# A change to a kernel

A Trainium2 kernel in raw Bass. Each change is traced through the code before it is run; then its result is given, and at the end why.

## The inputs

From the reference program:

~~~python
D_MODEL = 1024
BATCH = 1
SEQ = 512
DEPTH = 1
HEAD_DIM = 64
POOL_WIDTH = D_MODEL // 4
POOL_WINDOWS = (2, 4, 8, 16)
POOL_GROUPS = len(POOL_WINDOWS)
POOL_GROUP_DIM = POOL_WIDTH // POOL_GROUPS
ATTN_WIDTH = D_MODEL - POOL_WIDTH
ATTN_HEADS = ATTN_WIDTH // HEAD_DIM
DILATION_CFG = ((128, 1), (512, 4), (2048, 16))
N_DIL = len(DILATION_CFG)
HEADS_PER_DIL = ATTN_HEADS // N_DIL
ATTN_OUT_WIDTH = HEADS_PER_DIL * HEAD_DIM
IN_PROJ_WIDTH = POOL_WIDTH + 3 * ATTN_WIDTH
OUT_PROJ_WIDTH = POOL_WIDTH + ATTN_OUT_WIDTH
ROT_DIM = HEAD_DIM // 4
ROPE_THETA = 500000.0
D_FF = 11 * D_MODEL // 4
CONV_WIDTH = 3
BLOCK = 128
NORM_EPS = 1e-6
N_MOD = 6
MEM_LEN = 256
CONV_W = 512
ATT_HEADS = 8
ATT_DH = 64
ATT_W = ATT_HEADS * ATT_DH
MOBA_BLOCK = 256
MOBA_TOPK = 3
Q_CHUNK = 16
MEM_HEADS = 4
MEM_DH = 128
MEM_W = MEM_HEADS * MEM_DH
NUM_BUCKETS = 32
MAX_EXACT = NUM_BUCKETS // 2
MAX_DISTANCE = 1024
D_FF_2 = 2816
FFN_CONV_WIDTH = 3
N_BRANCHES = 3
RMS_EPS = 1e-6
NEG = -1e30
def setup_inputs(seed=0):
    out = dict(first_inputs(seed))
    for name, value in second_inputs(seed + 1).items():
        if name != "x":
            out[name + "_2"] = value
    return out
def setup_inputs(seed=0):
    import zlib
    import numpy as np
    out = dict(_drawn_inputs(seed))
    spreads = {}
    factors = {'b_pool': 3.358,
     'conv_b': 5.073,
     'g_mem_2': 8.0,
     'b_gate_2': 8.0,
     'ffn_conv_b_2': 7.692,
     'rel_bias_2': 8.0}
    for name, (base, spread) in spreads.items():
        noise = np.random.default_rng([zlib.crc32(name.encode()), seed]).standard_normal(out[name].shape)
        drawn = base * np.exp(spread * noise) if base else spread * noise
        out[name] = __import__('jax').numpy.asarray(drawn.astype(out[name].dtype))
    for name, factor in factors.items():
        out[name] = (out[name] * factor).astype(out[name].dtype)
    return out
~~~

## The kernel

This version passes the check below. Parts that the changes do not touch are left out, as marked.

~~~python
from contextlib import ExitStack
import concourse.bass as bass
from concourse import mybir
F32 = mybir.dt.float32
F32R = mybir.dt.float32r
I32 = mybir.dt.int32
ACT = mybir.ActivationFunctionType
ALU = mybir.AluOpType
X = mybir.AxisListType.X
P = 128
D = 1024
S = 512
# ... lines 13 to 22 left out
GH = 4
POOL_PAD = 16
WINDOWS = (2, 4, 8, 16)
HEADS2 = 8
MEM = 256
# ... lines 28 to 34 left out
C_FREQ, C_SEL, C_RC, C_RW, C_END = 384, 392, 648, 680, 810
# ... lines 36 to 80 left out
def build(nc, a, out):
    ctx = ExitStack()
    with ctx:
        def sb(name, shape, dt=F32):
            return ctx.enter_context(nc.sbuf_tensor(name, shape, dt))
        def sem(name):
            return ctx.enter_context(nc.semaphore(name))
# ... lines 88 to 92 left out
        small = sb("small", [P, 64])
        front = (nc.sbuf_base + 31) // 32 * 32
        tile_bytes = 4 * KD * S
        ctx.enter_context(nc.sbuf_tensor("front", [P, 3 * KD * S + 16], F32))
        xT = nc.alloc_sbuf_tensor_at("xT", [P, KD, S], F32, offset=front)
        hpH = nc.alloc_sbuf_tensor_at("hpH", [P, KD, S], F32R, offset=front)
        hH = nc.alloc_sbuf_tensor_at("hH", [P, KD, S], F32R, offset=front + tile_bytes)
        hpL = nc.alloc_sbuf_tensor_at("hpL", [P, KD, S], F32R, offset=front + tile_bytes)
        hL = nc.alloc_sbuf_tensor_at("hL", [P, KD, S], F32R, offset=front + 2 * tile_bytes)
        raw = sb("raw", [P, 2, KD, UC])
        WH = sb("WH", [P, 2, KD, UC], F32R)
        WL = sb("WL", [P, 2, KD, UC], F32R)
        base = (nc.sbuf_base + 31) // 32 * 32
        room = nc.sbuf_usable_end - base
        ctx.enter_context(nc.sbuf_tensor("arena", [P, (room - 64) // 4], F32))
        def at(name, shape, kib, dt=F32):
            free = 4
            for n in shape[1:]:
                free *= n
            assert kib * 1024 + free <= room - 64, (name, kib * 1024 + free, room)
            return nc.alloc_sbuf_tensor_at(name, shape, dt, offset=base + int(kib * 1024))
        sq = at("sq", [P, 2, S], 104.0625)
        nt = at("nt", [P, 2, S], 4)
        dl = at("dl", [P, 4, S], 8)
        posi = at("posi", [P, GROUPS * TT], 30, I32)
        posf = at("posf", [P, GROUPS * TT], 30.5)
        trig = at("trig", [P, 5, GROUPS * TT, 8], 31)
        u = at("u", [P, 2, POOL_PAD + S], 8)
        win = at("win", [P, 2, POOL_PAD + S], 12.5)
        qtok = at("qtok", [P, 2, TT, UC], 17)
        rope = at("rope", [P, 4, TT, GH, 8], 25)
        wpool = at("wpool", [P, 2, DH], 28)
        K = at("K", [P, C_END - P], 99.5)
        adap = at("adap", [P, 2, KD, ADA_W], 33)
        arow = at("arow", [1, 2, ADA_W], 65)
        adaw = at("adaw", [P, 3, ADA_K, ADA_W], 69)
        acc = at("acc", [P, 2, ADA_W], 93)
        md = at("md", [P, len(TILES1), 2, GH], 28.5)
        qT = at("qT", [P, 6, S], 33)
        kT = at("kT", [P, 6, S], 45)
        V1 = at("V1", [P, TT, GROUPS, UC], 57)
        S1 = at("S1", [P, 2, 2, 2, 2 * P], 69)
        PT1 = at("PT1", [P, 2, 2, GH * P], 77)
        oT = at("oT", [P, 6, S], 85)
        stats = at("stats", [GH, 2, GROUPS, S], 0)
        cosT = at("cosT", [P, GROUPS, TT, 8], 98)
        sinT = at("sinT", [P, GROUPS, TT, 8], 98.5)
        negm = at("negm", [P, len(TILES1), GH], 99)
        alpha = at("alpha", [GH, GROUPS, S], 17)
        amax = at("amax", [GH, 2, S], 23)
        comb = at("comb", [P, 3, S], 69)
        y1 = at("y1", [P, KD, S], 33)
        hidH = at("hidH", [P, KF, S], 0, F32R)
        hidL = at("hidL", [P, KF, S], 44, F32R)
        act = at("act", [P, 4, S], 88)
        yff = at("yff", [P, KD, S], 88)
        hot = at("hot", [BUCKETS, 2 * REL], 96)
        rel = at("rel", [BUCKETS, HEADS2], 101)
        rrow = at("rrow", [HEADS2, REL], 101.25)
        cc = at("cc", [P, 4, S + 2], 8)
        md2 = at("md2", [P, 3, len(TILES23)], 17)
        bufAH = at("bufAH", [P, 4, S], 20, F32R)
        bufAL = at("bufAL", [P, 4, S], 28, F32R)
        bufBH = at("bufBH", [P, 4, S], 36, F32R)
        bufBL = at("bufBL", [P, 4, S], 44, F32R)
        merged = at("merged", [P, KD, S], 52)
        mgH = at("mgH", [P, KD, S], 36, F32R)
        mgL = at("mgL", [P, KD, S], 88, F32R)
        sg = at("sg", [P, 2, S], 68)
        q2 = at("q2", [P, 4, S], 72)
        k2 = at("k2", [P, 4, S], 80)
        V2 = at("V2", [P, TT, HEADS2 * DH], 88)
        W0 = at("W0", [P, 4, S], 8)
# ... lines 166 to 171 stand in the diff
        qm = at("qm", [P, 4, S], 8)
        y2 = at("y2", [P, KD, S], 72)
        memH = bufAH[:].rearrange("p c (e m) -> p (c e) m", e=2)
        memL = bufAL[:].rearrange("p c (e m) -> p (c e) m", e=2)
        ps = ctx.enter_context(nc.psum_tensor("ps", [P, 8, 512], F32))
        scratch = nc.dram_tensor("bias_rows", (HEADS2, P, REL), F32, kind="Internal")
        ident = ident_t[:]
        def v(name, n=0, count=1):
            t, r, _ = VEC[name]
            if isinstance(n, int):
                return vec[:, t, r + n:r + n + count]
            return vec[:, t, bass.ds(n + r, count)]
        k_loaded = sem("k_loaded")
        vec_loaded = sem("vec_loaded")
        x_loaded = sem("x_loaded")
        pos_loaded = sem("pos_loaded")
        wpool_loaded = sem("wpool_loaded")
        raw_loaded = [sem("raw_loaded0"), sem("raw_loaded1")]
        ada_loaded = [sem(f"ada_loaded{i}") for i in range(3)]
        adap_loaded = [sem(f"adap_loaded{i}") for i in range(4)]
        ident_loaded = sem("ident_loaded")
        row_summed = sem("row_summed")
        row_copied = sem("row_copied")
        row_turned = sem("row_turned")
        ada_used = sem("ada_used")
        ada_summed = sem("ada_summed")
        ada_turned = sem("ada_turned")
        hi_done = sem("hi_done")
        lo_done = sem("lo_done")
        pe_seg = sem("pe_seg")
        banks_read = [sem("banks_read0"), sem("banks_read1")]
        ones_ready = sem("ones_ready")
        x_back = sem("x_back")
        silu_exp = sem("silu_exp")
        cact_ready = sem("cact_ready")
        angle_ready = sem("angle_ready")
        trig_ready = sem("trig_ready")
        mod_summed = sem("mod_summed")
        mod_ready = sem("mod_ready")
        sq_ready = sem("sq_ready")
        ss_added = sem("ss_added")
        var_ready = sem("var_ready")
        std_ready = sem("std_ready")
        diag_ready = sem("diag_ready")
        rstd_ready = sem("rstd_ready")
        scaled = sem("scaled")
        h_hi = sem("h_hi")
        h_lo = [sem("h_lo_dve"), sem("h_lo_pool")]
        shifted = sem("shifted")
        spread_hi = sem("spread_hi")
        spread_lo = [sem("spread_lo_dve"), sem("spread_lo_act"), sem("spread_lo_pool")]
        delta_ready = sem("delta_ready")
        x_added = [sem("x_added_pool"), sem("x_added_dve")]
        rope_done = sem("rope_done")
        turned = sem("turned")
        turn_read = sem("turn_read")
        s_done = sem("s_done")
        s_read = sem("s_read")
        negm_ready = sem("negm_ready")
        exp_done = sem("exp_done")
        pt_done = sem("pt_done")
        pt_read = sem("pt_read")
        pv_done = sem("pv_done")
        pv_read = sem("pv_read")
        pool_mixed = sem("pool_mixed")
        pool_done = sem("pool_done")
        pool_val = sem("pool_val")
        cat_hi = sem("cat_hi")
        cat_lo = sem("cat_lo")
        gap_ready = sem("gap_ready")
        gap_exp = sem("gap_exp")
        alpha_ready = sem("alpha_ready")
        alpha_spread = sem("alpha_spread")
        attn_ready = sem("attn_ready")
        seeded = sem("seeded")
        gate_conv = sem("gate_conv")
        val_conv = sem("val_conv")
        gelu_done = sem("gelu_done")
        hid_ready = sem("hid_ready")
        hid_hi = sem("hid_hi")
        hid_lo = sem("hid_lo")
        hot_loaded = sem("hot_loaded")
        rel_done = sem("rel_done")
        rrow_ready = sem("rrow_ready")
        rrow_stored = sem("rrow_stored")
        bias_loaded = sem("bias_loaded")
        pads_zero = sem("pads_zero")
        conv_y = sem("conv_y")
        conv_hi = sem("conv_hi")
        conv_lo = sem("conv_lo")
        s2_done = sem("s2_done")
# ... lines 263 to 269 stand in the diff
        o2_hi = sem("o2_hi")
        o2_lo = sem("o2_lo")
        merged_ready = sem("merged_ready")
        m_hi = sem("m_hi")
        m_lo = sem("m_lo")
        mem_loaded = sem("mem_loaded")
        out_stored = sem("out_stored")
        act_own = sem("act_own")
        dve_own = sem("dve_own")
        pool_own = sem("pool_own")
        def unit(w, n, nk):
            return w[:, n, :].rearrange("p (k n) -> p k n", n=UC), nk
        def unit_source(d):
            if d < D_OUT:
                return unit(a["w_in"], d, KD)
            if d < D_UP1:
                return unit(a["w_out"], d - D_OUT, 4)
            if D_DOWN1 <= d < D_IN2 or d >= D_DOWN2:
                w, r = (a["w_down"], d - D_DOWN1) if d < D_IN2 else (a["w_down_2"], d - D_DOWN2)
                g, q = r // 4, r % 4
                part = w[:, g, UC * DOWN_K0[q]:UC * (DOWN_K0[q] + DOWN_K[q])]
                return part.rearrange("p (k n) -> p k n", n=UC), DOWN_K[q]
            if D_UP1 <= d < D_DOWN1 or D_UP2 <= d < D_DOWN2:
                w, r = (a["w_up"], d - D_UP1) if d < D_IN2 else (a["w_up_2"], d - D_UP2)
                return unit(w, r, KD)
            if d < D_BR0:
                return unit(a["w_in_2"], d - D_IN2, KD)
            if D_KV <= d < D_KV + 4:
                return unit(a["w_mem_kv_2"], d - D_KV, KD)
            if D_KV + 4 <= d < D_BR1:
                return unit(a["w_in_2"], 12 + d - D_KV - 4, KD)
            if d < D_OUT2:
                br, d0, w = next((i, x, y) for i, x, y in (
                    (2, D_BR2, a["w_mem_out_2"]), (1, D_BR1, a["w_attn_out_2"]), (0, D_BR0, a["w_conv_out_2"])) if d >= x)
                j, r = (d - d0) // 2, (d - d0) % 2
                if r == 0:
                    return unit(a["w_in_2"], 14 + 4 * br + j, KD)
                return unit(w, j, 4)
            return unit(a["w_out_2"], d - D_OUT2, KD)
        def split_chunks(d):
            if D_UP1 <= d < D_DOWN1 + 2 or D_UP2 <= d < D_DOWN2 + 2:
                return KD
            return unit_source(d)[1]
        def key_blocks(n):
            return sum(t[2] for t in TILES1[:n])
        def pairs_before(n):
            return sum(1 for t in TILES23[:n] if t[0] == "mem" or t[2] % 2 == 1)
        steps = [("start",), ("warm", 30), ("ada_row", 0), ("ada", 0), ("ada", 1)]
        steps += [("squares", N_PRE1, k) for k in range(KD)] + [("ada_turn", 0), ("row_turn", 0), ("ada_turn", 1)]
        steps += [("norm", N_PRE1), ("split", 0), ("ada_end", 0), ("apply", N_PRE1, 0, 4), ("ada_row", 1), ("seg", D_IN, 0, 0, 4)]
        steps += [("row_turn", 1), ("ada_end", 1), ("apply", N_PRE1, 4, KD), ("split", 1)]
        e = r = 0
        for d in range(D_IN, D_OUT):
            steps += [("seg", d, 0, 4 if d == D_IN else 0, KD)]
            if d >= 2 and (d - 1) % 3 in (1, 2):
                steps += [("rope", r)]
                r += 1
            if 0 < d <= ADA_REST:
                steps += [("ada_turn", ADA_FIRST + d - 1)]
            if d < ADA_REST:
                steps += [("ada", ADA_FIRST + d)]
            if d == D_IN:
                steps += [("trig",)]
            steps += [("seg", d, 1), ("evac_in", d)]
            if d == 3:
                steps += [("spread_lo",)]
            steps += [("split", d + 2)]
            if d < 3:
                steps += [("spread_hi", k) for k in range(3 * d, min(3 * d + 3, KD))]
            if d in (1, 2, 4, 5):
                steps += [("windows", d // 4, (d - 1) % 3, d + 2)]
            if d >= 2 and (d - 1) % 3 in (1, 2):
                steps += [("turn", e)]
                e += 1
# ... lines 344 to 459 left out
        def tile2(n):
            kind, i, h, nb = TILES23[n]
            return (kind, i, h, nb, h // 2, DH * (h % 2)) if kind == "self" else (kind, i, h, nb, h, 0)
# ... lines 463 to 511 left out
        def _(pool):
# ... lines 513 to 554 left out
            def windows(m, half, cut_before):
# ... lines 556 to 573 left out
                link(pool.tensor_tensor(t[r, 16:32], t[r, 16:32], rc, ALU.mult))
                pool.tensor_tensor(u[r, m, 16:32], t[r, 16:32], u[r, m, 16:32], ALU.subtract).then_inc(pool_mixed, 1)
                link(pool.tensor_scalar(t[r, 32:end], t[r, 32:end], K[r, C_RW + m:C_RW + m + 1], None, ALU.mult))
# ... lines 577 to 580 left out
        def _(sc):
# ... lines 582 to 793 left out
            def front2(n):
                kind, i, h, nb, _, _ = tile2(n)
                sc.wait_ge(negm2_ready, n + 1)
                if kind == "self":
                    t, scale = S2[:, n % 2, 0:P * nb], 1.0
                    src = t
                else:
                    t, scale = S2[:, n % 2, 0:P * nb], P ** -0.5
                    src = ps[:, 4 + n % 2, 0:P * nb]
                sc.activation(t, src, ACT.Exp, bias=md2[:, 0, n:n + 1], scale=scale,
                              accum_out=md2[:, 1, n:n + 1]).then_inc(exp2_done, 1)
            def mid2(n):
                nb = tile2(n)[3]
                sc.wait_ge(pt2_done, n + 1)
# ... lines 808 to 810 left out
            def back2(n):
                kind, i, h, _, c, row = tile2(n)
# ... lines 813 to 840 left out
        def _(ve):
# ... lines 842 to 846 left out
            def start():
# ... lines 848 to 852 left out
                ve.tensor_tensor(small[:, 32:40], small[:, 24:32], v("c", 0, 8), ALU.mult).then_inc(cact_ready, 1)
                link(ve.tensor_tensor(small[:, 16:18], v("b_pool", 0, 2), v("pool_scale", 0, 2), ALU.mult))
# ... lines 855 to 857 left out
            def trig_angles():
# ... lines 859 to 862 left out
                link(ve.tensor_tensor(trig[:, 0, :, :], posf[:].unsqueeze(2).broadcast_to([P, nb, 8]),
                                      K[:, C_FREQ:C_FREQ + 8].unsqueeze(1).broadcast_to([P, nb, 8]), ALU.mult))
# ... lines 865 to 867 left out
                for out_row, turns in ((2, 0.0), (3, 0.25)):
                    link(ve.tensor_scalar(trig[:, 1, :, :], trig[:, 0, :, :], 1.0 / TWO_PI, turns, ALU.mult, ALU.add))
# ... lines 870 to 872 left out
                    for c in (c1, c2, c3):
                        link(ve.scalar_tensor_tensor(out=trig[:, 4, :, :], in0=trig[:, 1, :, :], scalar=-c,
                                                     in1=prev, op0=ALU.mult, op1=ALU.add))
# ... lines 876 to 879 left out
            def ada(n):
# ... lines 881 to 885 left out
                for k in range(KD):
# ... lines 887 to 890 left out
                    if k == 0:
                        ins = ve.tensor_scalar(total, w, c, None, ALU.mult)
                    elif k < KD - 1:
                        ins = ve.scalar_tensor_tensor(out=total, in0=w, scalar=c, in1=total, op0=ALU.mult, op1=ALU.add)
                    else:
                        if n >= 2:
                            ve.wait_ge(ada_turned, n - 1)
                        ins = ve.scalar_tensor_tensor(out=acc[:, n % 2, :], in0=w, scalar=c, in1=total, op0=ALU.mult, op1=ALU.add)
# ... lines 899 to 904 left out
            def ada_end(part):
                if part < 2:
# ... lines 907 to 912 left out
                    ve.scalar_tensor_tensor(out=colA[:, 0, ks], in0=mod[:, 8 + 4 * part:12 + 4 * part], scalar=1.0,
                                            in1=v("g_pre_mix", 4 * part, 4), op0=ALU.add, op1=ALU.mult).then_inc(mod_ready, 1)
# ... lines 915 to 918 left out
                ve.tensor_tensor(colA[:, 1, :], mod[:, 16:24], v("g_post_mix", 0, 8), ALU.mult).then_inc(mod_ready, 1)
                ve.scalar_tensor_tensor(out=colA[:, 2, :], in0=mod[:, 32:40], scalar=1.0, in1=v("g_pre_ffn", 0, 8),
                                        op0=ALU.add, op1=ALU.mult).then_inc(mod_ready, 1)
                ve.tensor_tensor(colA[:, 3, :], mod[:, 40:48], v("g_post_ffn", 0, 8), ALU.mult).then_inc(mod_ready, 1)
                ve.wait_ge(mod_ready, 5)
            def norm(n):
# ... lines 925 to 929 left out
                link(ve.tensor_tensor(own_sums, ps[:, 5, 0:c * P].rearrange("p (t q) -> p t q", t=c),
                                      ident.unsqueeze(1).broadcast_to([P, c, P]), ALU.mult))
                link(ve.tensor_reduce(nt[:, 0, 12:12 + c], own_sums, X, ALU.add))
                ve.tensor_scalar(nt[:, 0, 0:c], nt[:, 0, 12:12 + c], 1.0 / D, EPS, ALU.mult, ALU.add).then_inc(var_ready, 1)
                ve.wait_ge(std_ready, n + 1)
                link(ve.reciprocal(nt[:, 0, 8:8 + c], nt[:, 0, 4:4 + c]))
                for t in range(c):
                    ins = ve.tensor_scalar(nt[:, 1, t * P:(t + 1) * P], ident, nt[:, 0, 8 + t:9 + t], None, ALU.mult)
                ins.then_inc(diag_ready, 1)
                ve.wait_ge(rstd_ready, n + 1)
            def apply(n, k0=0, k1=KD):
                src, w = norm_source[n]
                hi, lo = (memH, memL) if n == N_MEM else (hH, hL)
                for k in range(k0, k1 + 2):
                    if k < k1:
                        if k >= 4:
                            wait_h(ve, n, k - 4)
                        ve.scalar_tensor_tensor(out=dl[:, k % 4, 0:w], in0=src[:, k, :], scalar=gains[n][:, k:k + 1],
                                                in1=ps[:, 4, 0:w], op0=ALU.mult, op1=ALU.mult).then_inc(scaled, 1)
# ... lines 949 to 953 left out
            def resid(n):
                src, w = norm_source[n]
                for k in range(KD):
                    if k >= 4:
                        wait_x(ve, n, k - 4)
                    ve.scalar_tensor_tensor(out=dl[:, k % 4, :], in0=src[:, k, :], scalar=gains[n][:, k:k + 1],
                                            in1=ps[:, 4, :], op0=ALU.mult, op1=ALU.mult).then_inc(delta_ready, 1)
# ... lines 961 to 976 left out
            def turn(e):
# ... lines 978 to 987 left out
                for i, (x, y) in enumerate(((t1, cos), (t2, sin), (t2, cos), (t1, sin))):
                    ins = ve.tensor_tensor(rope[:, i, :, :, :], x, y, ALU.mult)
# ... lines 990 to 996 left out
            def front(n):
# ... lines 998 to 1010 left out
                ve.tensor_scalar(negm[:, n, :], md[:, n, 0, :], -DH ** -0.5, None, ALU.mult).then_inc(negm_ready, 1)
# ... lines 1012 to 1025 left out
            def combine():
# ... lines 1027 to 1033 left out
                link(ve.tensor_tensor(stats[:, 1, :, :], stats[:, 1, :, :], alpha[:], ALU.mult))
# ... lines 1035 to 1037 left out
                ve.tensor_tensor(alpha[:], alpha[:], amax[:, 1, :].unsqueeze(1).broadcast_to(wide), ALU.mult
                                 ).then_inc(alpha_ready, 1)
                for hp in range(2):
# ... lines 1041 to 1043 left out
                    for g in range(GROUPS):
                        ins = ve.tensor_tensor(comb[:, g, :], oT[:, 2 * g + hp, :], ps[:, 4 * (1 - hp) + g, :], ALU.mult)
# ... lines 1046 to 1052 left out
            def up(f):
# ... lines 1054 to 1057 left out
                with ve.Fori(0, FF_PAIRS) as j:
                    n = [0]
                    def conv(m, half):
# ... lines 1061 to 1068 left out
                        ve.scalar_tensor_tensor(out=t[:, 1:S], in0=z[:, 0:S - 1], scalar=w1, in1=t[:, 1:S],
                                                op0=ALU.mult, op1=ALU.add).then_inc(dve_own, 1)
                        ve.wait_ge(dve_own, j * per + (own0 + n[0]))
                        return ve.scalar_tensor_tensor(out=t[:, 2:S], in0=z[:, 0:S - 2], scalar=w0, in1=t[:, 2:S],
                                                       op0=ALU.mult, op1=ALU.add)
# ... lines 1074 to 1079 left out
                    for m in range(2):
# ... lines 1081 to 1086 left out
                        ve.tensor_tensor(act[:, m, :], act[:, m, :], other, ALU.mult).then_inc(hid_ready, 1)
# ... lines 1088 to 1095 left out
                ve.tensor_tensor(rrow[:, 0:S], ps[0:HEADS2, 6, :], hot[0:HEADS2, REL:REL + S], ALU.add).then_inc(rrow_ready, 1)
                ve.tensor_tensor(rrow[:, S:REL], ps[0:HEADS2, 7, 0:P], hot[0:HEADS2, REL + S:2 * REL], ALU.add
                                 ).then_inc(rrow_ready, 1)
            def evac_in2(d):
                r = d - D_IN2
                kind, j = r // 2, r % 2
                if kind == 0 and j == 0:
                    for k in (KD - 2, KD - 1):
                        wait_h(ve, N_PRE2, k)
                    ve.memset(cc[:, :, 0:2], 0.0).then_inc(pads_zero, 1)
                elif kind == 1:
                    ve.wait_ge(pe_seg, 2 * d + 2)
                    ve.wait_ge(banks_read[j], bank_use(d - 2) + 1)
                    t = cc[:, 2 * j:2 * j + 2, 2:]
                    ve.tensor_tensor(t, t, banks(d), ALU.mult).then_inc(banks_read[j], 1)
                elif kind == 2:
                    ve.wait_ge(banks_read[j], bank_use(d))
                    ve.wait_ge(pads_zero, 2)
                    for m in range(2):
                        c = 2 * j + m
                        link(ve.tensor_scalar(nt[:, m, :], cc[:, c, 2:2 + S], v("conv_mix_w_2", 8 + c), None, ALU.mult))
                        for tap in (1, 0):
                            link(ve.scalar_tensor_tensor(out=nt[:, m, :], in0=cc[:, c, tap:tap + S],
                                                         scalar=v("conv_mix_w_2", 4 * tap + c), in1=nt[:, m, :],
                                                         op0=ALU.mult, op1=ALU.add))
                    ve.wait_ge(pe_seg, 2 * d + 2)
                    for m in range(2):
                        c = 2 * j + m
                        if j == 1:
                            ve.wait_ge(conv_lo, c - 1)
                        ve.tensor_tensor(sq[:, m, :], nt[:, m, :], ps[:, 2 * pair_of(d) + m, :], ALU.mult
                                         ).then_inc(banks_read[j] if m else conv_y, 1)
                    for m in range(2):
                        c = 2 * j + m
                        ve.wait_ge(conv_hi, c + 1)
                        ve.tensor_tensor(bufAL[:, c, :], sq[:, m, :], bufAH[:, c, :].bitcast(F32), ALU.subtract
                                         ).then_inc(conv_lo, 1)
            def evac_br(d):
                br = next(i for i, d0 in ((2, D_BR2), (1, D_BR1), (0, D_BR0)) if d >= d0)
                j, r = (d - (D_BR0, D_BR1, D_BR2)[br]) // 2, (d - D_BR0) % 2
                if not r:
                    return
                g = d - 1
                ve.wait_ge(banks_read[pair_of(g)], bank_use(g) + 1)
                for m in range(2):
                    c = 2 * j + m
                    ve.wait_ge(pe_seg, 2 * d + 1 + m)
                    z = ps[:, 2 * pair_of(d) + m, :]
                    ins = ve.tensor_tensor(sg[:, m, :], sg[:, m, :], z, ALU.mult)
                    if m == 0:
                        link(ins)
                    else:
                        ins.then_inc(banks_read[pair_of(d)], 1)
                        ve.wait_ge(banks_read[pair_of(d)], bank_use(d) + 1)
                    if br == 0:
                        ve.tensor_copy(merged[:, c, :], sg[:, m, :]).then_inc(merged_ready, 1)
                    else:
                        ve.tensor_tensor(merged[:, c, :], merged[:, c, :], sg[:, m, :], ALU.add).then_inc(merged_ready, 1)
            def front2(n):
                kind, i, h, nb, _, _ = tile2(n)
                w = P * nb
                ve.wait_ge(s2_done, n + 1)
                if n >= 2:
                    ve.wait_ge(pt2_done, n - 1)
                if kind == "self":
                    if n == 0:
                        ve.wait_ge(bias_loaded, 32)
                    bias = (W0 if h < 4 else W1)[:, h % 4, S - w:S]
                    ve.scalar_tensor_tensor(out=S2[:, n % 2, 0:w], in0=ps[:, 4 + n % 2, 0:w], scalar=DH ** -0.5, in1=bias,
                                            op0=ALU.mult, op1=ALU.add).then_inc(s2_read, 1)
                    ve.wait_ge(s2_read, n + 1)
                    ve.tensor_reduce(md2[:, 0, n:n + 1], S2[:, n % 2, 0:w], X, ALU.max, negate=True).then_inc(negm2_ready, 1)
                else:
                    link(ve.tensor_reduce(md2[:, 2, n:n + 1], ps[:, 4 + n % 2, 0:w], X, ALU.max))
# ... lines 1170 to 1180 stand in the diff
                    return
                hi, lo = (bufBH, bufBL) if kind == "self" else (bufAH, bufAL)
                q = slice(i * P, (i + 1) * P)
                ve.wait_ge(o2_hi, pairs_before(n) + 1)
                ve.tensor_tensor(lo[:, c, q], ps[:, 7, 0:P], hi[:, c, q].bitcast(F32), ALU.subtract).then_inc(o2_lo, 1)
            def merge(c):
                ve.wait_ge(m_hi, c + 1)
                ve.tensor_tensor(mgL[:, c, :], merged[:, c, :], mgH[:, c, :].bitcast(F32), ALU.subtract).then_inc(m_lo, 1)
            walk({"start": start, "trig": trig_angles, "ada": ada, "ada_end": ada_end, "norm": norm, "apply": apply, "resid": resid, "evac_in": evac_in,
                  "spread_lo": spread_lo_tiles, "rope": turn, "pool": pool_step, "front": front, "back": back,
                  "combine": combine, "up": up,
                  "bias_rows": bias_rows, "evac_in2": evac_in2, "evac_br": evac_br, "front2": front2, "mid2": mid2,
                  "lo2": lo2, "merge": merge})
        @block.tensor
        def _(pe):
            def ada_row(n):
                if n == 0:
                    pe.wait_ge(cact_ready, 1)
                for k in range(KD):
                    if k % ADA_K == 0:
                        pe.wait_ge(adap_loaded[2 * n + k // ADA_K], 16)
                    mm = pe.matmul(ps[0:1, 2 + 5 * n, :], small[:, 32 + k:33 + k], adap[:, n, k, :], start=(k == 0), stop=(k == KD - 1))
                mm.then_inc(row_summed, 1)
            def row_turn(n):
                pe.wait_ge(row_copied, n + 1)
                for m in range(ADA_W // P):
                    col = ADA_W // P * ADA_PE[n] + m
                    mm = pe.matmul(ps[:, 3, col:col + 1], arow[:, n, m * P:(m + 1) * P], ones[0:1, 0:1], start=True, stop=True)
                mm.then_inc(row_turned, 1)
            def ada_turn(n):
                pe.wait_ge(ada_summed, n + 1)
                bank = 3 if n < ADA_FIRST else 7
                if n == 0:
                    pe.wait_ge(ones_ready, 1)
                for m in range(ADA_W // P):
                    col = ADA_W // P * ADA_DVE[n] + m
                    mm = pe.matmul(ps[:, bank, col:col + 1], acc[:, n % 2, m * P:(m + 1) * P], ones[:, 0:1], start=True, stop=True)
                mm.then_inc(ada_turned, 1)
            def squares(n, k):
                w = norm_source[n][1]
                if n == 0 and k == 0:
                    pe.wait_ge(ones_ready, 1)
                if k == 0 and n:
                    pe.wait_ge(var_ready, n)
                pe.wait_ge(sq_ready, KD * n + k + 1)
                pe.matmul(ps[:, 5, 0:w], ones[:], sq[:, k % 2, 0:w], start=(k == 0), stop=(k == KD - 1)
                          ).then_inc(ss_added, 1)
            def norm(n):
                pe.wait_ge(diag_ready, n + 1)
                for t in range(norm_source[n][1] // P):
                    mm = pe.matmul(ps[:, 4, t * P:(t + 1) * P], ones[:], nt[:, 1, t * P:(t + 1) * P], start=True, stop=True)
                mm.then_inc(rstd_ready, 1)
            def warm(count):
                pe.wait_ge(ones_ready, 1)
                for _ in range(count):
                    pe.matmul(ps[:, 7, 0:P], ones[:], ones[:], start=True, stop=True)
            def product(out, lhs, rhs, first, last):
                for i, (x, y) in enumerate(((0, 0), (0, 1), (1, 0))):
                    mm = pe.matmul(out, lhs[x], rhs[y], start=(first and i == 0), stop=(last and i == 2))
                return mm
            def source_of(d):
                if D_DOWN1 <= d < D_IN2 or d >= D_DOWN2:
                    return hidH, hidL
                for d0, buf in ((D_BR0, (bufAH, bufAL)), (D_BR1, (bufBH, bufBL)), (D_BR2, (bufAH, bufAL))):
                    if d0 <= d < d0 + 8 and (d - d0) % 2:
                        return buf
                if D_KV <= d < D_KV + 4:
                    return memH, memL
                if D_OUT2 <= d < D_UP2:
                    return mgH, mgL
                return (hpH, hpL) if 3 < d < D_OUT else (hH, hL)
            first_of = {D_IN: N_PRE1, D_IN2: N_PRE2, D_KV: N_MEM}
            def seg(d, m, k_from=0, k_to=None):
# ... lines 1254 to 1282 left out
                if not by_token(d):
# ... lines 1284 to 1286 left out
                    for k in range(k_from, nk if k_to is None else k_to):
                        if d in first_of:
                            wait_h(pe, first_of[d], k)
                        for half in (0, 1) if d in first_of else (m,):
                            cols = slice(half * P, (half + 1) * P)
                            mm = product(ps[:, 2 * p + half, 0:w], (WH[:, s, k, cols], WL[:, s, k, cols]),
                                         (src[0][:, k0 + k, :], src[1][:, k0 + k, :]),
                                         k == 0 and q == 0, k == nk - 1 and (not down or q == 3))
                            if d in first_of and k == nk - 1 and half == 0:
                                mm.then_inc(pe_seg, 1)
                else:
                    tiles = (m,) if d >= D_KV else (2 * m, 2 * m + 1)
                    for t in tiles:
                        o = ps[:, 2 * p + m, t % 2 * UC:t % 2 * UC + UC] if d < D_KV else ps[:, 2 * p + m, 0:UC]
                        for k in range(nk):
                            if d == 4 and t == 0:
                                pe.wait_ge(spread_lo[SPREAD_BY[k][0]], SPREAD_BY[k][1])
                            mm = product(o, (src[0][:, k, P * t:P * t + P], src[1][:, k, P * t:P * t + P]),
                                         (WH[:, s, k, :], WL[:, s, k, :]), k == 0, k == nk - 1)
                if k_to is None or k_to == nk:
                    mm.then_inc(pe_seg, 1)
            def turn(e):
                pe.wait_ge(rope_done, 2 * e + 2)
                for hp in range(2):
                    if e:
                        pe.wait_ge(turn_read, 2 * (e - 1) + hp + 1)
                    for t in range(TT):
                        mm = pe.transpose(ps[:, 5 + hp, t * P:(t + 1) * P], qtok[:, e % 2, t, hp * P:(hp + 1) * P], ident)
                    mm.then_inc(turned, 1)
            def pool_step():
# ... lines 1317 to 1320 left out
                for m in range(2):
                    for half in range(2):
                        r = slice(64 * half, 64 * half + 64)
                        mm = pe.matmul(ps[r, 2 * m + half, :], wpool[r, m, :], u[r, m, POOL_PAD:], start=True, stop=True)
                    mm.then_inc(pool_done, 1)
            def front(n):
# ... lines 1327 to 1331 left out
                for q in range(2):
                    for e in range(2):
                        r = slice(64 * e, 64 * e + 64)
                        mm = pe.matmul(ps[:, 4 + e, 256 * q:256 * q + P * nk], qT[r, 2 * g + q, P * b:P * b + P],
                                       kT[r, 2 * g + q, k0:k0 + P * nk], start=True, stop=True)
                mm.then_inc(s_done, 1)
            def mid(n):
                pe.wait_ge(exp_done, GH * (n + 1))
                for kb in range(TILES1[n][2]):
# ... lines 1341 to 1343 left out
                    for x in range(GH):
                        mm = pe.transpose(ps[:, 6, P * x:P * x + P],
                                          S1[:, n % 2, x // 2, x % 2, P * kb:P * kb + P], ident)
                    mm.then_inc(pt_done, 1)
            def back(n):
                g, b, nk = TILES1[n]
                pe.wait_ge(pt_read, key_blocks(n + 1))
                if n:
                    pe.wait_ge(pv_read, 2 * n)
                else:
                    pe.wait_ge(mod_ready, 5)
                pe.wait_ge(banks_read[pair_of(3 + 3 * g)], bank_use(3 + 3 * g) + 1)
                for q in range(2):
                    for e in range(2):
                        h = 2 * q + e
                        for kb in range(nk):
                            pe.matmul(ps[64 * e:64 * e + 64, 7, P * q:P * q + P],
                                      V1[:, b - nk + 1 + kb, g, DH * h:DH * h + DH],
                                      PT1[:, n % 2, kb, P * (2 * e + q):P * (2 * e + q) + P],
                                      start=(kb == 0), stop=(kb == nk - 1))
                for i in range(2):
                    mm = pe.transpose(ps[0:GH, 7, P * (2 + i):P * (3 + i)], md[:, n, i, :], ident)
                mm.then_inc(pv_done, 1)
            def combine():
                pe.wait_ge(alpha_ready, 1)
                pe.wait_ge(pool_val, 4)
                for hp in range(2):
                    for g in range(GROUPS):
                        mm = pe.matmul(ps[:, 4 * (1 - hp) + g, :], K[0:GH, C_SEL + P * hp:C_SEL + P * hp + P],
                                       alpha[:, g, :], start=True, stop=True)
                    mm.then_inc(alpha_spread, 1)
            def up(f):
                d0 = (D_UP1, D_UP2)[f]
                done = 2 * FF_PAIRS * f
                first = (N_PREF1, N_PREF2)[f]
                pe.wait_ge(banks_read[0], bank_use(d0))
                pe.wait_ge(banks_read[1], bank_use(d0))
                with pe.Fori(0, FF_PAIRS) as j:
                    for half in range(2):
                        pe.wait_ge(lo_done, j * 8 + 4 * (d0 + half + 1))
                        if half == 0:
                            pe.wait_ge(gate_conv, j * 2 + (2 + done))
                        elif f == 0:
                            pe.wait_ge(hid_ready, j * 2 + 2)
                        else:
                            pe.wait_ge(val_conv, j * 2 + 2)
                        def tile(k, m):
                            cols = slice(m * P, (m + 1) * P)
                            mm = product(ps[:, 2 * half + m, :], (WH[:, half, k, cols], WL[:, half, k, cols]),
                                         (hH[:, k, :], hL[:, k, :]), k == 0, k == KD - 1)
                            if k == KD - 1:
                                mm.then_inc(pe_seg, 1)
                        if half == 0:
                            for k in range(KD):
                                wait_h(pe, first, k)
                                tile(k, 0)
                                tile(k, 1)
                        else:
                            for m in range(2):
                                for k in range(KD):
                                    tile(k, m)
            def bias_rows():
                pe.wait_ge(hot_loaded, 32)
                pe.matmul(ps[0:HEADS2, 6, :], rel[:], hot[:, 0:S], start=True, stop=True)
                pe.matmul(ps[0:HEADS2, 7, 0:P], rel[:], hot[:, S:REL], start=True, stop=True).then_inc(rel_done, 1)
            def front2(n):
                kind, i, h, nb, c, row = tile2(n)
                if n >= 2:
                    pe.wait_ge(exp2_done, n - 1)
                qs = slice(i * P, (i + 1) * P)
                if kind == "self":
                    if n == 0:
                        pe.wait_ge(banks_read[0], bank_use(D_BR0))
                        pe.wait_ge(banks_read[1], bank_use(D_BR0 + 1))
                    r = slice(row, row + DH)
                    mm = pe.matmul(ps[:, 4 + n % 2, 0:P * nb], q2[r, c, qs], k2[r, c, 0:P * nb], start=True, stop=True)
                else:
                    if n == len(TILES2):
                        pe.wait_ge(banks_read[0], bank_use(D_BR1))
                        pe.wait_ge(banks_read[1], bank_use(D_BR1 + 1))
                    mm = pe.matmul(ps[:, 4 + n % 2, 0:MEM], qm[:, c, qs], mk[:, c, :], start=True, stop=True)
# ... lines 1425 to 1435 stand in the diff
                pe.wait_ge(pt2_read, n + 1)
                if pairs_before(n):
                    pe.wait_ge(o2_lo, pairs_before(n))
                for b in range(nb):
                    if kind == "self":
                        out, val = ps[row:row + DH, 7, 0:P], V2[:, b, DH * h:DH * h + DH]
                    else:
                        out, val = ps[:, 7, 0:P], mv[:, b, P * h:P * h + P]
                    mm = pe.matmul(out, val, PT2[:, n % 2, P * b:P * b + P], start=(b == 0), stop=(b == nb - 1))
                mm.then_inc(pv2_done, 1)
            walk({"ada_row": ada_row, "row_turn": row_turn, "ada_turn": ada_turn, "warm": warm, "squares": squares, "norm": norm, "seg": seg, "turn": turn, "pool": pool_step, "front": front,
                  "mid": mid, "back": back, "combine": combine, "up": up, "bias_rows": bias_rows, "front2": front2,
                  "mid2": mid2, "back2": back2})
def tables():
    import numpy as np
    t = np.zeros((P, C_END), np.float32)
    t[:, C_ID:C_ID + P] = np.eye(P)
    q, kk = np.arange(P)[:, None], np.arange(P)[None, :]
    k = t[:, P:]
    k[:, C_PREV:C_PREV + P] = np.where(kk >= q, 0.0, NEG)
    k[:, C_CAUSAL:C_CAUSAL + P] = np.where(kk <= q, 0.0, NEG)
    k[:, C_BLOCK:C_BLOCK + P] = np.where((kk <= q) & (kk % 4 == q % 4), 0.0, NEG)
    k[:, C_FREQ:C_FREQ + 8] = np.float32(500000.0) ** (-np.arange(0, 16, 2, dtype=np.float32) / np.float32(16))
    for x in range(GH):
        e, c = x // 2, x % 2
        k[x, C_SEL + P * c + 64 * e:C_SEL + P * c + 64 * e + 64] = 1.0
    for g, w in enumerate(WINDOWS):
        r = slice(64 * (g % 2), 64 * (g % 2) + 64)
        k[r, C_RC + 16 * (g // 2):C_RC + 16 * (g // 2) + 16] = 1.0 / np.minimum(np.arange(16) + 1.0, w)
        k[r, C_RW + g // 2] = 1.0 / w
    hot = np.zeros((BUCKETS, 2 * REL), np.float32)
    dist = np.arange(S)
    far = np.maximum(dist, BUCKETS // 2).astype(np.float32)
    large = BUCKETS // 2 + (np.log(far / np.float32(16)) / np.float32(np.log(64.0)) * np.float32(16)).astype(np.int32)
    bucket = np.where(dist < BUCKETS // 2, dist, np.minimum(large, BUCKETS - 1))
    hot[bucket[::-1], np.arange(S)] = 1.0
    hot[:, REL + S:] = NEG
    return t, hot
def kernel(**inputs):
    import numpy as np
    import concourse.bacc as bacc
    from concourse.bass_utils import run_bass_kernel_spmd
    def packed(w, cols, width=UC, k_parts=1):
        w = np.asarray(w)
        w = w.reshape(w.shape[-2], w.shape[-1])
        nk = w.shape[0] // P
        t = np.stack([w[:, c:c + width] for c in cols]).reshape(len(cols), k_parts, nk // k_parts, P, width)
        return np.ascontiguousarray(t.transpose(3, 0, 1, 2, 4)).reshape(P, len(cols) * k_parts, nk // k_parts * width)
    nc = bacc.Bacc("TRN2", target_bir_lowering=False, num_devices=1)
    arrays, aps, given = {}, {}, {}
    table, hot = tables()
    across = range(0, D, UC)
    pairs = [c for j in range(FF_PAIRS) for c in (j * UC, D_FF + j * UC)]
    in2 = [c + h * UC for c in (512, 1024, 0, 1536, 2048, 2560, 3072) for h in range(2)]
    given["w_ada"] = packed(inputs["w_ada"], range(0, 6 * D, ADA_W), ADA_W, KD // ADA_K)
    given["w_in"] = packed(inputs["w_in"], [0] + [UC + part * 768 + g * UC for g in range(GROUPS) for part in range(3)])
    given["w_in_2"] = packed(inputs["w_in_2"], in2 + [3584 + c for c in range(0, 3 * D, UC)])
    for name in ("w_up", "w_up_2"):
        given[name] = packed(inputs[name], pairs)
    for name in ("w_out", "w_down", "w_conv_out_2", "w_attn_out_2", "w_mem_kv_2", "w_mem_out_2", "w_out_2", "w_down_2"):
        given[name] = packed(inputs[name], across)
    vec = np.zeros((P, 4, P), np.float32)
    for name, (t, r, n) in VEC.items():
        src, off = ("ffn_conv_w_2", 88) if name == "ffn_conv_w_2b" else (name, 0)
        vec[:, t, r:r + n] = np.asarray(inputs[src]).reshape(-1, P)[off:off + n].T
    x = np.asarray(inputs["x"]).reshape(S, KD, P).transpose(2, 1, 0)
    mem = np.asarray(inputs["mem_2"]).reshape(MEM, KD, P).transpose(2, 1, 0)
    pos = np.asarray(inputs["positions"]).reshape(S)
    near, far = pos.reshape(TT, P).T, pos.reshape(P, TT)
    given.update(vec=vec, x=x, mem_2=mem, positions=np.concatenate([near, far, far], axis=1),
                 w_pool=np.asarray(inputs["w_pool"]).reshape(4, DH, DH),
                 rel_bias_2=np.asarray(inputs["rel_bias_2"]).reshape(BUCKETS, HEADS2), table=table, hot=hot)
    for name, t in given.items():
# ... lines 1509 to 1514 left out
~~~

## The check

Each version is built for the chip and then run in the instruction-level simulator with its race detector on. The run must end, and the outputs must be finite and agree with the reference within bounds. A version can fail by a data race, a semaphore race, a deadlock, NaN or inf, wrong values, a read of memory that it has not written, or a refusal by the build. The simulator fills memory that was never written with NaN and refuses most reads of bytes that still belong to an earlier tile. The race detector takes semaphore waits and drains, with what follows from them, as order. Queue order serves between TensorE's matmuls and transposes, except in the row-tile case below; on another engine it does not order a compute instruction's write after an earlier compute instruction's read, whatever the distance. It also counts as data races, when nothing orders them, two engines on one PSUM bank and 32-partition quadrant, reads included; two matmuls from different row tiles of one tiling mode into one bank and quadrant; and two Pool instructions in which different Q7 cores both read or both write the same 16 partitions, the cores being counted from each operand's start partition. A wait on an engine's compute instruction covers its earlier compute instructions. Most reads of SBUF or PSUM bytes last written under another tensor's name are refused, padding included.

## Change 1, to the kernel above

~~~diff
--- before.py
+++ after.py
@@ -166,6 +166,7 @@
         W1 = at("W1", [P, 4, S], 96)
         S2 = at("S2", [P, 2, S], 0)
         PT2 = at("PT2", [P, 2, S], 4)
+        inv_diag = at("inv_diag", [P, 2, P], 17.5)
         memT = at("memT", [P, KD, MEM], 80)
         mk = at("mk", [P, MEM_HEADS, MEM], 88)
         mv = at("mv", [P, MEM // P, MEM_HEADS * P], 92)
@@ -263,7 +264,7 @@
         s2_read = sem("s2_read")
         negm2_ready = sem("negm2_ready")
         exp2_done = sem("exp2_done")
-        p2_scaled = sem("p2_scaled")
+        diag2_ready = sem("diag2_ready")
         pt2_done = sem("pt2_done")
         pt2_read = sem("pt2_read")
         pv2_done = sem("pv2_done")
@@ -1170,11 +1171,11 @@
                     ve.tensor_scalar(md2[:, 0, n:n + 1], md2[:, 2, n:n + 1], -P ** -0.5, None, ALU.mult
                                      ).then_inc(negm2_ready, 1)
             def mid2(n):
-                w = P * tile2(n)[3]
                 ve.wait_ge(exp2_done, n + 1)
+                if n >= 2:
+                    ve.wait_ge(pt2_done, n - 1)
                 link(ve.reciprocal(md2[:, 2, n:n + 1], md2[:, 1, n:n + 1]))
-                ve.tensor_scalar(S2[:, n % 2, 0:w], S2[:, n % 2, 0:w], md2[:, 2, n:n + 1], None, ALU.mult
-                                 ).then_inc(p2_scaled, 1)
+                ve.tensor_scalar(inv_diag[:, n % 2, :], ident, md2[:, 2, n:n + 1], None, ALU.mult).then_inc(diag2_ready, 1)
             def lo2(n):
                 kind, i, h, _, c, row = tile2(n)
                 if kind == "self" and row == 0:
@@ -1425,11 +1426,12 @@
                 mm.then_inc(s2_done, 1)
             def mid2(n):
                 nb = tile2(n)[3]
-                pe.wait_ge(p2_scaled, n + 1)
+                pe.wait_ge(diag2_ready, n + 1)
                 if n:
                     pe.wait_ge(pt2_read, n)
                 for b in range(nb):
-                    mm = pe.transpose(ps[:, 6, P * b:P * b + P], S2[:, n % 2, P * b:P * b + P], ident)
+                    mm = pe.matmul(ps[:, 6, P * b:P * b + P], S2[:, n % 2, P * b:P * b + P], inv_diag[:, n % 2, :],
+                                   start=True, stop=True)
                 mm.then_inc(pt2_done, 1)
             def back2(n):
                 kind, i, h, nb, c, row = tile2(n)
~~~

### Trace

1. The diff, in order.
   - Allocation: `inv_diag` [P,2,P] F32 at 17.5 KiB.
   - Semaphore: `p2_scaled` gives way to `diag2_ready`.
   - DVE `mid2`: drops the in-place scaling of `S2`, adds a `pt2_done >= n-1` wait, and writes `inv_diag[:, n%2, :]` as identity times reciprocal.
   - PE `mid2`: waits on `diag2_ready` and turns each transpose into a matmul of `S2` block by `inv_diag`, into bank 6.

2. Arithmetic. A matmul gives `lhsT.T @ rhs`, as the Trainium skill's TensorE page states. Here out[k,q] = sum over q' of S2[q',k] * diag[q',q] = S2[q,k]/sum[q]. That equals the transpose of the scaled rows. The denominator varies by query q, which is a partition of `S2`, so the diagonal sits on the correct side. Off-diagonal terms are zero times finite exponentials. Both operands are F32 in SBUF with 128 rows and 128 columns, and the output is F32 in PSUM. These are legal.

3. PSUM. For nb=4 the blocks cover columns 0..511 of bank 6, all 2 KiB. Each block is one complete product with `start=True`. Clearing written-bits leaves earlier data in place and no block accumulates later. The wait `pt2_read >= n` keeps its role for reuse of bank 6.

4. `S2` producers and readers. ACT `front2(n)` writes the exponentials and increments `exp2_done`. DVE `mid2(n)` waits `exp2_done >= n+1`, then increments `diag2_ready`; PE waits `n+1` on that. PE therefore follows ACT by the chain. For reuse, DVE `front2(n)` waits `pt2_done >= n-1`, meaning tile n-2 has been read. ACT in a mem tile writes `S2` only after `negm2_ready`, which follows that DVE wait. Tiles 0, 1, 2 need `pt2_done` of none, none and 1; tile 47 needs 46. These hold.

5. `inv_diag` slot reuse. Tile 2 writes slot 0 after `pt2_done >= 1`, so tile 0's matmuls are complete. Tile 47 writes slot 1 after 46, covering tile 45. The wait needs only matmuls from two tiles before, so it adds no cycle.

6. Placement in bytes. `md2` starts at 17*1024 = 17408. Self tiles are four query blocks by eight heads, 32; mem tiles are four by four heads, 16; `len(TILES23)` is then 48, although its definition is left out. `md2` takes 3*48*4 = 576 bytes, to 17984. `inv_diag` starts at 17920. The two overlap by 64 bytes. Element `md2[:,2,n]` lies at 17408 + (96+n)*4, so n=32 lands exactly on 17920. Hence `md2[:,2,32+j]` shares bytes with `inv_diag[:,0,j]`, j=0..15. Self tiles never use those columns; mem tiles do.

7. Is a shared byte read under the wrong name or with the wrong value? The PE waits force a lookahead of at most one: `front2(n+2)` needs PE `mid2(n)`. Assume the pipelined order F32, F33, M32, F34, M33. F33 writes and consumes `md2[:,2,33]` as the maximum. M32 writes the reciprocal to `md2[:,2,32]`, then fills all of `inv_diag[:,0,:]`, column 1 included. The raw maximum at 33 is dead by then. F34 waits `pt2_done >= 33`, so PE has read slot 0 before `md2[:,2,34]` is overwritten. M33 comes later in the queue, so its reciprocal also follows that read and its scalar is freshly written under `md2`.

8. Same-engine hazards in that order. M32's write covers column 33, last read by F33's `tensor_scalar`. Between them stands the linked reciprocal, and a wait on it covers earlier DVE instructions. M32's output also contains its own scalar operand at column 0. The `[P,1]` scalar is one value per partition, broadcast along the row; the Trainium skill's DVE operands page says it is converted on load. The value is therefore taken as one scalar, not reread as column 0 is replaced. The skill gives no explicit rule for this alias.

9. Middle trip, n=40: F41 precedes M40, and M40 rewrites slot 0 whole. PE reads it. F42 waits `pt2_done >= 41` before touching column 10, and M41 follows F42. This closes in the same way.

10. Last trip: no F48 exists. M47 writes `md2[:,2,47]`, which is `inv_diag[:,0,15]`, while PE `mid2(46)` reads slot 0. M47's own waits are `exp2_done >= 48` and `pt2_done >= 46`; neither covers PE tile 46, which signals 47. Does anything else? `lo2(45)` waits `o2_hi` for tile 45, which rests on PE `back2(45)`. If the walk is M46, back 45, M47, that back follows `mid2(46)` on PE. A wait on it covers the earlier matmuls and, by `diag2_ready`, M46's own write. With `lo2(45)` ahead of M47 on DVE the alias is ordered. If `lo2` lags further, it is a data race. The step list for these tiles is left out, as is ACT `back2`'s wait.

11. Neighbouring storage. `cc` ends at 8192+8224 = 16416, `W0` and `qm` end at 16 KiB, and `bufAH` begins at 20 KiB. `inv_diag` ends at 18944. Older occupants (`qtok`, `alpha`, `hidH`) belong to finished phases before `front2(0)`, and `md2` beside it already depends on that. Both slots are written in full before PE reads them. The next `hidH` writes come after the mem results have been consumed through PE back steps.

12. Weighing. The riskiest access is DVE's reciprocal into `md2[:,2,n]` for odd mem tiles, against PE's read of `inv_diag[:,0,:]`. `front2(n+1)`'s `pt2_done` wait closes it in the pipelined order, and at n=47 `lo2(45)` closes it in the usual three-stage drain. Everything else follows. The forecast leans to a pass, with a data race on those 64 bytes as the main alternative, since the order is not printed.

Verdict before the run: it passes the check (chance of passing: 60 in 100).

### Result

The version failed with a data race.

~~~text
RaceCondition: Single-core race (core 0)
WRITE(md2_93) without proper synchronization with prior op READ(inv_diag_109) which is PE instruction #4854, but this WRITE is only synchronized with PE instructions through #4852.
Prior Instruction I-9138 :  PE Matmult out=[dt.float32@ps_set+3200:[[4096, 128], [1, 128]]] in=[dt.float32@inv_diag_109_set:[[256, 128], [1, 128]], dt.float32@S2_107_set+128:[[1024, 128], [1, 128]]] start_tensor_calc=True stop_tensor_calc=True tile_size=(128, 128) tile_position=(0, 0)  update:S[pt2_done]++1
Current Instruction I-4298 : DVE Reciprocal wait:S[pt2_done]>=46 out=[dt.float32@md2_93_set+143:[[144, 128], [1, 1]]] in=[dt.float32@md2_93_set+95:[[144, 128], [1, 1]]]  update:S[dve_own]++1
~~~

## Trying a fix

Step 10 found this, on step 6's 64-byte overlap: tile 47's reciprocal writes `md2` element 143 = 96 + 47, which is `inv_diag[:,0,15]`, while PE's second matmul of tile 46 reads slot 0. `pt2_done` >= 46 covers only tile 45.

~~~diff
--- before.py
+++ after.py
@@ -167,5 +167,5 @@
         S2 = at("S2", [P, 2, S], 0)
         PT2 = at("PT2", [P, 2, S], 4)
-        inv_diag = at("inv_diag", [P, 2, P], 17.5)
+        inv_diag = at("inv_diag", [P, 2, P], 18)
         memT = at("memT", [P, KD, MEM], 80)
         mk = at("mk", [P, MEM_HEADS, MEM], 88)
~~~

`inv_diag` now takes bytes 18432 to 19456, past the end of `md2` at 17984 and short of `bufAH` at 20480, so the shared bytes are gone. Its slots still wait on `pt2_done`. Earlier occupants `qtok`, `alpha` and `hidH` also covered the old place. The remaining risk is a second fault behind the race, such as the matmul's rounding against the bounds or ordering in left-out steps; a pass is strongly favoured. Chance of passing: 94 in 100.

The patched version passed the check.

The pass confirms that separating the two buffers removes the race; the patched version was not run on a chip. The patch cures the fault: no byte is shared between `md2` and `inv_diag`, so no wait had to be added. The end of `md2` at 17984 rests on `len(TILES23)` being 48, whose definition is left out; the row step of 144 elements in the race report, 3 * 48, bears it out. It gives up nothing, neither overlap between engines nor any part of the change. The forecast's reserves about rounding and left-out steps were not borne out by the check.

## Why change 1 failed

The rule is that a wait on an engine's compute instruction orders what follows it after the instruction that it counts and after that engine's earlier compute instructions, and after no later one. `pt2_done >= n - 1` reaches the matmuls of tile n-2. That is enough for the `inv_diag` slot of tile n-2, but not for the other slot, which the alias exposed while tile n-1 could still be reading it. Before the change the bytes from the end of `md2` to `bufAH` held no buffer of this phase among the printed allocations, and PE did not read `md2`.

On a chip. The Trainium skill's architecture page says that engines are ordered only by semaphores and calls unsynced concurrent access a real hazard. A stray value could enter tile 46's diagonal matrix; the damage itself was not run.

The trace in hindsight. Step 10 reached the exact pair and left it to a condition: "With `lo2(45)` ahead of M47 on DVE the alias is ordered." That placement, and the PE order behind it, rest on the step list that is left out. Step 12 took them as given, and its claim that `lo2(45)` closes n=47 "in the usual three-stage drain" is the false one. The race report shows that no wait implying `mid2(46)` stood before the reciprocal.

Step 6 already had the overlap, and step 10 already had the wait that falls one tile short. The closures of steps 7 and 9 for middle tiles rest on another unprinted order, `front2(n+1)` before `mid2(n)`, though the report names no race there. An overlap of two buffers live together, held off only by assumed orders, deserved the data-race forecast.

To carry over. When a new buffer is placed at a fixed offset, compute the neighbour's end in bytes. If two live buffers overlap, test each write through one name against the reads and writes of the other, both for order and for whether the old value is still needed, the final trip included, where the look-ahead stage that supplied the wait no longer runs.
